# A change to a kernel

A Trainium2 kernel in raw Bass. Each change is traced through the code before it is run; then its result is given, and at the end why.

## The inputs

From the reference program:

~~~python
D_MODEL = 1024
BATCH = 1
SEQ = 1024
DEPTH = 2
DEC_BATCH = 1
DEC_SEQ = 64
PAST_LEN = 1024
CHUNK = 64
D_MIX = D_MODEL
A_WIDTH = D_MIX // 2
A_BLOCKS = 8
A_BLOCK_W = A_WIDTH // A_BLOCKS
CONV_W = 4
LRU_C = 8.0
B_HEAD_DIM = 64
B_WIDTH = D_MIX // 4
B_HEADS = B_WIDTH // B_HEAD_DIM
IDX_HEADS = 8
IDX_DIM = 32
TOPK_MAX = 256
C_HALF = 32
C_HEAD_DIM = 2 * C_HALF
C_WIDTH = D_MIX // 4
C_HEADS = C_WIDTH // C_HEAD_DIM
Q_BLOCK = 128
EPS = 1e-6
IN_SIZES = (A_WIDTH, A_WIDTH, B_WIDTH, B_WIDTH, B_WIDTH, B_WIDTH, IDX_HEADS * IDX_DIM, IDX_DIM, IDX_HEADS,
            C_WIDTH, C_WIDTH, C_WIDTH, C_WIDTH)
D_IN = sum(IN_SIZES)
kernel_name = 'hybrid_rglru_dsa_diffattn_stream_step'
~~~

The reference program's inputs, by name, type and shape:

~~~text
x_prompt: float32 [1, 1024, 1024]
x_sample: float32 [1, 64, 1024]
cache_a_conv: float32 [2, 1, 3, 512]
state_a_h: float32 [2, 1, 512]
cache_b_k: float32 [2, 1, 1024, 4, 64]
cache_b_v: float32 [2, 1, 1024, 4, 64]
cache_b_kidx: float32 [2, 1, 1024, 32]
cache_c_k: float32 [2, 1, 1024, 4, 64]
cache_c_v: float32 [2, 1, 1024, 4, 64]
norm_pre: float32 [2, 1024]
norm_post: float32 [2, 1024]
w_in: float32 [2, 1024, 3368]
w_out: float32 [2, 1024, 1024]
a_conv_w: float32 [2, 4, 512]
a_conv_b: float32 [2, 512]
a_rg_w: float32 [2, 8, 64, 64]
a_rg_b: float32 [2, 512]
a_in_w: float32 [2, 8, 64, 64]
a_in_b: float32 [2, 512]
a_lambda: float32 [2, 512]
c_lam_q1: float32 [2, 32]
c_lam_k1: float32 [2, 32]
c_lam_q2: float32 [2, 32]
c_lam_k2: float32 [2, 32]
c_subln: float32 [2, 64]
~~~

## The kernel

This version passes the check below. Parts that the changes do not touch are left out, as marked.

~~~python
import concourse.bass as bass
from concourse import mybir
from contextlib import ExitStack
DEPTH = 2
P = 128
DM = 1024
KT = DM // P
NPR, NSA = 1024, 64
N = NPR + NSA
NT = 9
SAMPLE = NT - 1
PAST = 1024
AW = 512
AJ = AW // P
TAPS = 4
AXW = (TAPS - 1) + NPR + (TAPS - 1) + NSA
ACW = AXW - (TAPS - 1)
AS0 = NPR + TAPS - 1
HB, DB = 4, 64
HC, DC = 4, 64
CHALF = 32
HI, DI = 8, 32
TOPK = 256
EPS = 1e-6
LRU_C = 8.0
BW = 256
UW = 256
BANK = 512
LOWEST = -3.4028234663852886e38
MASKED = -1e30
UNITS = ["iq", "ik", "ax0", "ax1", "cq", "bq", "ag0", "ag1", "ck", "bk", "cv", "bg", "cg", "bv"]
RING = 2
C_CONVW, C_CONVB, C_RB, C_IB, C_LAM, C_BUF, C_H0 = 0, 16, 20, 24, 28, 32, 44
C_GPRE, C_INIT, C_LAMV, C_SUB = 48, 56, 58, 58 + 4 * CHALF
C_N = C_SUB + DC
def rows(t):
    return P if t < SAMPLE else NSA
def width(t):
    return P * (t + 1) if t < SAMPLE else PAST + NSA
def pieces(w):
    return [(c, min(BANK, w - c)) for c in range(0, w, BANK)]
def even_pieces(w):
    n = -(-w // BANK)
    return [(w // n * i, BANK * i, w // n) for i in range(n)]
TOKENS = [(0, 384), (384, 384), (768, 320)]
FBANKS = 4
GATE = [(0, 364), (364, 364), (728, 363)]
TMG = {u: [(0, 2), (2, 4), (4, 6), (6, 8), (8, 9)] for u in UNITS[10:13]}
TMG[UNITS[13]] = [(0, 2), (2, 4), (4, 5), (5, 6), (6, 7), (7, 8), (8, 9)]
GATES_AT = [3, 6, 9, 12]
ROOT_AT = 16
SCORED = [t for t in range(NT) if width(t) > TOPK]
# ... lines 53 to 56 left out
SCW = _at
IXW = SCW // 2 + N
ORDER = [7, SAMPLE, 6, 0, 1, 2, 3, 4, 5]
BITS = 31
SPLITS = [6, 2, BITS - 8]
SHARED = 10
ACT_TILES = [6, 7, SAMPLE]
DVE_TILES = [t for t in SCORED if t not in ACT_TILES]
ND = len(DVE_TILES)
NS = len(SCORED)
COUNTS_AT = [0, 0, 1, 2, 2, 3, 4, 4, 5, 6]
FIRST_PROJ = 0
QUOTA = {0: (2, 3), 1: (2, 2), 2: (2, 2), 3: (3, 2), 4: (2, 2), 5: (2, 2), 6: (2, 1)}
YTR = 2
NARROW_MIX = (1, 3)
LATE, NEXT_LATE = ORDER[-1], ORDER[-2]
EARLY_X = [[0, 1, 2], [t for t in range(3, NT) if t not in ORDER[-2:]]]
NARROW_END = 7
FIRST_X = 3
EARLY_LOWS = 4
ROWS_AT = {-1: [("tm", "bv", 2), ("tm", "bv", 3)], 0: [("tm", "bv", 4)], 1: [("tm", "bv", 5), ("tm", "bv", 6)]}
LAST_ROWS = sum(ROWS_AT.values(), [])
def units_of(t, kind):
    return 2 if t == SAMPLE else 4
ATT = [(t, kind, h) for t in ORDER for kind in "CB" for h in range(units_of(t, kind))]
NTH = [ORDER.index(t) for t, _, _ in ATT]
FIRST = [NTH.index(n) for n in range(NT)] + [len(ATT)]
FIRST_B = [FIRST[n] + units_of(ORDER[n], "C") for n in range(NT)]
def maps_of(i):
    t, kind, _ = ATT[i]
    return 2 if kind == "C" else 1
def paired(i):
    return i == 0 or (i < len(ATT) and maps_of(i) == maps_of(i - 1) == 2)
def last_map(n, kind):
    i = (FIRST_B[n] if kind == "C" else FIRST[n + 1]) - 1
    return ("qk", i, maps_of(i) - 1)
def proj_steps(t):
    return KT if t == SAMPLE else 2 * KT
def mix_place(n):
    return 1 if n in NARROW_MIX else 2 if n == NT - 1 else 0
def same_place(n):
    return [m for m in range(n) if mix_place(m) == mix_place(n)]
# ... lines 99 to 106 left out
    def scores(i):
        if not begun[0] <= i < len(units):
            return []
        begun[0] = i + 1
        return [[("qk", i, m)] + ([("qk2", i, m)] if units[i][0] == SAMPLE else []) + [("exp", i, m)]
                for m in range(maps_of(i))]
# ... lines 113 to 188 left out
    def mm(u, s, p):
        return [("mm", u, s, p, k) for k in range(KT)]
    def between(products, at):
        new = []
        for k, product in enumerate(products):
            new += [("xt", at[k])] if k in at else []
            new.append(product)
        return new
# ... lines 197 to 202 left out
    def after_piece(done):
        new = []
        for late, parts in enumerate(((0,), (1,), (2,))):
            if done - late in GATES_AT:
                j = GATES_AT.index(done - late)
                new += [("ga", j, g, p) for p in parts for g in range(2)]
        if done == ROOT_AT:
            new.append(("root",))
        return new
# ... lines 212 to 241 left out
KPIECES = [(u, s, p) for u in ("ck", "bk") for s in range(2) for p in range(len(TOKENS))]
STAGE = 384
def moved(n):
    return sum(4 if u == "ck" else 2 for k, (u, _, _) in enumerate(KPIECES[:n]) if k % 2 == n % 2)
def put(n):
    return sum(4 if u == "ck" else 1 for k, (u, _, _) in enumerate(KPIECES[:n]) if k % 2 == n % 2)
STEPS = schedule()
FRONT = front()
STACKED = [n for n in range(NT) if ORDER[n] != SAMPLE]
PAD_C_AT = [FIRST_B[n] if ORDER[n] != SAMPLE else FIRST[n] + 1 for n in range(NT - 1)] + [None]
MAPS = [s for s in STEPS if s[0] == "qk"]
SLOT = {k: n for n, k in enumerate(MAPS)}
RINGJOB = {k: n for n, k in enumerate([("fm",) + s[1:4] if s[0] == "mm" else s for s in FRONT + LAST_ROWS
                                       if s[0] in ("ga", "tm") or (s[0] == "mm" and s[4] == 0)])}
RINGBANK = {k: 2 + k[2] % 2 if k[:2] == ("tm", "bv") else (n + 2) % FBANKS for k, n in RINGJOB.items()}
RINGNTH = {k: sum(RINGBANK[j] == RINGBANK[k] for j in list(RINGJOB)[:n]) for k, n in RINGJOB.items()}
RINGLAST = [max((k for k in RINGJOB if RINGBANK[k] == b), key=RINGJOB.get) for b in range(FBANKS)]
XJOB = {k: n for n, k in enumerate([s for s in FRONT if s[0] in ("xt", "iw", "iqs", "ix", "ixr")])}
UNIT_END = {u: ("fm", u, 1, 2) for u in UNITS[:10]} | {u: ("tm", u, len(TMG[u]) - 1) for u in UNITS[10:]}
UNIT_END["ik"] = ("fm", "ik", 0, 1)
IKW = N // 4
TJOB = {k: n for n, k in enumerate([s for s in STEPS if s[0] in ("tr", "ytr")])}
def halves_of(i):
    return 0 if maps_of(i) == 1 else 2 if width(ATT[i][0]) > BANK else 1
COMBINED = [0 if maps_of(i) == 1 else sum(halves_of(k) for k in range(i)) + 1 for i in range(len(ATT))]
def groups_of(i):
    return -(-(-(-width(ATT[i][0]) // P)) // 4)
def build(nc, x0, w_in, acst, gate_w, npost, w_out, ckT, kidxT, vcache,
          y, o_k, o_ik, o_v, o_conv, o_h):
    f32, bf16, i32, u16 = mybir.dt.float32, mybir.dt.bfloat16, mybir.dt.int32, mybir.dt.uint16
    ALU = mybir.AluOpType
    ACT = mybir.ActivationFunctionType
    X = mybir.AxisListType.X
    ctx = ExitStack()
    with ctx:
        f32r = mybir.dt.float32r
        room = [nc.sbuf_base]
        def region(name, cols):
            at = (room[0] + 31) // 32 * 32
            room[0] = at + 4 * cols
            return nc.alloc_sbuf_tensor_at(name, [P, cols], f32, offset=at), at
        def rounded(name, cols, at):
            return nc.alloc_sbuf_tensor_at(name, [P, cols], f32r, offset=at)
        def sb(name, cols, dt=f32):
            at = (room[0] + 31) // 32 * 32
            room[0] = at + cols * (2 if dt == bf16 else 4)
            return nc.alloc_sbuf_tensor_at(name, [P, cols], dt, offset=at)
# ... lines 289 to 342 left out
        qb = [rounded("qb_" + b, 4 * P, at)[:, :].rearrange("p (g c n) -> p g c n", g=2, c=2)
              for b, at in (("hi", at_xn + 4 * KT * DM), ("lo", at_w + 4 * 3904))]
        kraw_st = [r_q1[:, b * STAGE:(b + 1) * STAGE] for b in range(2)]
        klo_st = [rounded("klo%d" % b, STAGE, at_q0 + 4 * b * STAGE) for b in range(2)]
        gpost = r_ix[:, SCW // 2:SCW // 2 + DM]
        xres = r_sc[:, 4 * N:4 * N + DM]
        qsc = r_res[:, 0:4 * NSA].rearrange("p (c g n) -> p c g n", c=2, g=2)
        qsb = r_res[:, 8 * NSA:12 * NSA].rearrange("p (c h n) -> p c h n", c=2, h=2)
# ... lines 351 to 361 left out
        ysq = r_w[:, 2 * NT * P:2 * NT * P + DC]
        mixsq = r_w[:, :].bitcast(bf16)[:, 2 * (2 * NT * P + 1024 + DC):2 * (2 * NT * P + 1024 + DC) + DM]
        mixsq2 = mixsq.rearrange("p (s b) -> p s b", s=2)
        wg = r_res[:, :].rearrange("p (j g n) -> p j g n", j=AJ, g=2)
        res = r_res
        res2, gpost2 = (a[:, :].rearrange("p (s b) -> p s b", s=2) for a in (r_res, gpost))
        ssx, rsx = sm[:, 0:NT], sm[:, 16:16 + NT]
        iw = sm[:, 32:32 + NT * HI].rearrange("p (t h) -> p t h", t=NT)
# ... lines 370 to 378 left out
        msc, rsc = sm[:, 168:172], sm[:, 172:176]
        sso, rso, sso2 = sm[:, 176:178], sm[:, 178:180], sm[:, 180:181]
        hl = sm[:, 184:192].rearrange("p (j g) -> p j g", j=AJ)
        cvl = sm[:, 192:216].rearrange("p (j g c) -> p j g c", j=AJ, g=2)
# ... lines 383 to 389 left out
        ps = ctx.enter_context(nc.psum_tensor("ps", [P, 8 * BANK], f32))
        slot_ap = [ps[:, 0:3 * BANK], ps[:, 3 * BANK:6 * BANK]]
        tbank = ps[:, 6 * BANK:7 * BANK]
        obank = ps[:, 7 * BANK:7 * BANK + 2 * DC]
        banks = ps[:, :].rearrange("p (s b) -> p s b", b=BANK)
        mixbs = [banks[:, 2:4, :], banks[:, 4:6, :], banks[:, 0:2, :]]
        SEMS = []
        def sem(name):
            s = ctx.enter_context(nc.semaphore(name))
            SEMS.append(s)
            return s
# ... lines 401 to 407 left out
        o_filled, o_drained = sem("o_filled"), sem("o_drained")
        mix_filled, mix_drained = sem("mix_filled"), sem("mix_drained")
        x_in = [sem("x_in%d" % t) for t in range(NT)]
        cst_in, wg_zero, wg_in = sem("cst_in"), sem("wg_zero"), sem("wg_in")
# ... lines 412 to 418 left out
        dve_step, pool_step = sem("dve_step"), sem("pool_step")
# ... lines 420 to 423 left out
        qc_in, qb_in = sem("qc_in"), sem("qb_in")
        qs_ready, qp_zero = sem("qs_ready"), sem("qp_zero")
        kraw_ready, klo_ready, ksn_ready = sem("kraw_ready"), sem("klo_ready"), sem("ksn_ready")
        k_stored = [sem("k_stored0"), sem("k_stored1")]
        klo_in = [sem("klo_in0"), sem("klo_in1")]
        decay_done, gx_done = sem("decay_done"), sem("gx_done")
        m2_ready, root_ready = sem("m2_ready"), sem("root_ready")
        u_ready, h_ready, ya_ready = sem("u_ready"), sem("h_ready"), sem("ya_ready")
        hl_ready = sem("hl_ready")
        sel_ready = sem("sel_ready")
        cand_ready, act_counted = sem("cand_ready"), sem("act_counted")
        lam_s, lam_e, lam_ready = sem("lam_s"), sem("lam_e"), sem("lam_ready")
        negm_ready, comb_ready = sem("negm_ready"), sem("comb_ready")
        yh_ready, y_ready = sem("yh_ready"), sem("y_ready")
        yT_ready = sem("yT_ready")
        sso_ready, rso_ready, res_ready = sem("sso_ready"), sem("rso_ready"), sem("res_ready")
        xres_in, half_out = sem("xres_in"), sem("half_out")
        cst_next, w_next = sem("cst_next"), sem("w_next")
        end_filled, end_scaled, end_ready = sem("end_filled"), sem("end_scaled"), sem("end_ready")
        carry_sso, carry_rso, carry_mix = sem("carry_sso"), sem("carry_rso"), sem("carry_mix")
        carry_res, carry_stored = sem("carry_res"), sem("carry_stored")
        kc_in, gpost_in = sem("kc_in"), sem("gpost_in")
        wo_in, wo_in2 = sem("wo_in"), sem("wo_in2")
        stored, y_stored, ik_stored = sem("stored"), sem("y_stored"), sem("ik_stored")
        setup = ctx.enter_context(nc.semaphore("setup"))
        bits_made = ctx.enter_context(nc.semaphore("bits_made"))
        diag_made = ctx.enter_context(nc.semaphore("diag_made"))
        with nc.Block() as block:
            @block.sync
            def _(sp):
                for t in range(FIRST_X):
                    sp.dma_start(xt[t][:, :], x0[P * t:P * (t + 1), :]).then_inc(x_in[t], 16)
                    if t == 1:
                        sp.dma_start(cst[:, :], acst[0]).then_inc(cst_in, 16)
                sp.dma_start(ring[0], w_in[0, 0]).then_inc(w_ready[0], 16)
            @block.scalar
            def _(act):
                act.wait_ge(setup, 3)
                nc.scalar.activation(sm[64:P, 200:201], chunk[64:P, 0:1], ACT.Square)
# ... lines 463 to 486 left out
            def _(pool):
# ... lines 488 to 499 left out
                for h in range(2):
                    nc.gpsimd.tensor_copy(diag2[0:NSA, NSA * h:NSA * (h + 1)], diagm[0:NSA, 0:NSA])
        def on_slot(key, w=3 * BANK, r=P):
            slot = slot_ap[SLOT[key] % 2][0:r, :]
            if ATT[key[1]][0] != SAMPLE and SLOT[key] % 2:
                slot = slot[:, BANK:] if width(ATT[key[1]][0]) > BANK else ps[0:r, BANK:2 * BANK]
            return slot[:, 0:min(w, slot.shape[1])]
        def wait_filled(eng, key):
            n = SLOT[key]
            eng.wait_ge(filled[n % 2], n // 2 + 1)
        def wait_drained(eng, key):
            n = SLOT[key]
            eng.wait_ge(drained[n % 2], n // 2 + 1)
        def drains(ins, key):
            return ins.then_inc(drained[SLOT[key] % 2], 1)
        def on_ring(key, w=BANK, r=P):
            b = RINGBANK[key]
            return ps[0:r, BANK * b:BANK * b + w]
        def wait_ring_filled(eng, key):
            eng.wait_ge(ring_filled[RINGBANK[key]], RINGNTH[key] + 1)
        def wait_ring_drained(eng, key):
            eng.wait_ge(ring_drained[RINGBANK[key]], RINGNTH[key] + 1)
        def drains_ring(ins, key):
            return ins.then_inc(ring_drained[RINGBANK[key]], 1)
        def wait_unit(eng, u, s):
            for p in range(len(TOKENS)):
                wait_ring_drained(eng, ("fm", u, s, p))
        def on_x(key, w=2 * BANK, r=P):
            b = FBANKS + 2 * (XJOB[key] % 2)
            return ps[0:r, BANK * b:BANK * b + w]
        def wait_x_filled(eng, key):
            n = XJOB[key]
            eng.wait_ge(x_filled[n % 2], n // 2 + 1)
        def wait_x_drained(eng, key):
            n = XJOB[key]
            eng.wait_ge(x_drained[n % 2], n // 2 + 1)
        def drains_x(ins, key):
            return ins.then_inc(x_drained[XJOB[key] % 2], 1)
        def tokens_ready(eng):
            for key in RINGLAST:
                wait_ring_drained(eng, key)
        def sample_v(kt, kind, h):
            n = 2 * DB
            col = (0 if kind == "B" else BW) + n * h
            if kt < PAST // P:
                return vc[:, kt, col:col + n], P
            col = {"B": 0, "C": 2}[kind] * BW + n * h
            return vg[0:NSA, SAMPLE, col:col + n], NSA
# ... lines 548 to 578 left out
        def divide(dve, i, link):
# ... lines 580 to 597 left out
            if kind == "C":
                both = 4 // units_of(t, kind)
                for g in range(both):
# ... lines 601 to 604 left out
                    vec.scalar_tensor_tensor(ysq[0:r, :], yg, 1.0 / DC, yg, ALU.mult, ALU.mult,
                                             accum_out=msc[0:r, hg:hg + 1]).then_inc(yh_ready, 1)
        for layer in range(DEPTH):
            x_from = y if layer else x0
# ... lines 609 to 612 left out
            with nc.Block() as block:
                @block.sync
                def _(sp):
                    def load_next(t):
                        r0 = P * t
                        sp.dma_start(xt[t][0:rows(t), :], y[r0:r0 + rows(t), :]).then_inc(x_in[t], 16)
                    def load_unit(u):
                        if u >= RING:
                            wait_ring_filled(sp, UNIT_END[UNITS[u - RING]])
                        if UNITS[u] in ("cq", "ck"):
                            to, at = (a.rearrange("p k (s q d) -> p (k s) q d", s=2, q=4)
                                      for a in (ring[u % RING], w_in[layer, u]))
                            for q in range(4):
                                sp.dma_start(to[:, :, q, :], at[:, :, 2 * (q % 2) + q // 2, :])\
                                  .then_inc(w_ready[u % RING], 16)
                            return
                        sp.dma_start(ring[u % RING], w_in[layer, u]).then_inc(w_ready[u % RING], 16)
                    if has_prev:
                        load_unit(1)
                        r0 = P * LATE
                        sp.wait_ge(carry_res, 1)
                        sp.dma_start(y[r0:r0 + P, :], res[:, :]).then_inc(carry_stored, 16)
                    else:
                        for t in range(FIRST_X, NT):
# ... lines 637 to 677 left out
                    def cross_c(n):
                        r = rows(ORDER[n])
                        sp.wait_ge(qc_lo, 2 * STACKED.index(n) + 2)
                        for half in qc:
                            for q in range(4):
                                g, p0 = q % 2, CHALF * q
                                p1 = CHALF * (q + 1 - 2 * g)
                                sp.dma_start(half[p1:p1 + CHALF, g, :, 0:r].bitcast(f32),
                                             half[p0:p0 + CHALF, g, :, 0:r].bitcast(f32)).then_inc(qc_in, 16)
                    def cross_b(n):
                        r = rows(ORDER[n])
                        for half, ready in zip(qb, (qb_hi, qb_lo)):
                            sp.wait_ge(ready, 2 * STACKED.index(n) + 2)
                            for g in range(2):
                                sp.dma_start(half[DB * (1 - g):DB * (2 - g), g, :, 0:r].bitcast(f32),
                                             half[DB * g:DB * (g + 1), g, :, 0:r].bitcast(f32)).then_inc(qb_in, 16)
# ... lines 694 to 717 left out
                    def finish(n):
                        t = ORDER[n]
                        r, r0 = rows(t), P * t
                        if n >= 1:
                            sp.wait_ge(res_ready, n)
                        sp.dma_start(xres[0:r, :], x_from[r0:r0 + r, :]).then_inc(xres_in, 16)
                    def store(n):
                        t = ORDER[n]
                        r, r0 = rows(t), P * t
                        sp.wait_ge(res_ready, n + 1)
                        sp.dma_start(y[r0:r0 + r, :], res[0:r, :]).then_inc(y_stored, 16)
                    if has_prev:
                        sp.wait_ge(carry_stored, 16)
# ... lines 731 to 733 left out
                    for s in STEPS:
# ... lines 735 to 746 left out
                        elif s[0] == "rows" and s not in deferred:
                            if s == ended:
                                r0 = P * LATE
                                sp.wait_ge(res_ready, NT)
                                sp.dma_start(y[r0:r0 + P, 0:BANK], res[:, 0:BANK]).then_inc(y_stored, 16)
                                sp.wait_ge(end_ready, 1)
                                sp.dma_start(y[r0:r0 + P, BANK:DM], res[:, BANK:DM]).then_inc(y_stored, 16)
                                continue
                            store(s[1])
# ... lines 756 to 766 left out
                    if has_next:
                        sp.wait_ge(w_next, 16)
                        sp.wait_ge(cst_next, 16)
                        sp.wait_ge(xres_in, 16 * NT)
                    sp.wait_ge(y_stored, 16 * (NT - len(deferred) // 2 + (0 if has_next else 1)))
                    sp.wait_ge(stored, 16 * 6)
                    sp.wait_ge(ik_stored, 16)
                @block.gpsimd
                def _(pool):
                    steps = [0]
                    def link(ins):
                        steps[0] += 1
                        ins.then_inc(pool_step, 1)
                        pool.wait_ge(pool_step, steps[0])
                    def root_x(t, n):
                        r = rows(t)
                        pool.wait_ge(ss_ready, n)
                        link(nc.gpsimd.tensor_scalar(rsx[0:r, t:t + 1], ssx[0:r, t:t + 1], 1.0 / DM, EPS,
                                                     ALU.mult, ALU.add))
                        nc.gpsimd.tensor_tensor(rsx[0:r, t:t + 1], rsx[0:r, t:t + 1], mhalf[0:r, 0:1],
                                                ALU.pow).then_inc(rs_ready, 1)
                    if has_prev:
# ... lines 789 to 793 left out
                        pool.wait_ge(carry_mix, 1)
                        nc.gpsimd.tensor_tensor(res[:, :], res[:, :], xres[:, :], ALU.add).then_inc(carry_res, 1)
                        root_x(LATE, 1)
                        pool.wait_ge(carry_stored, 16)
# ... lines 798 to 910 left out
                    for s in STEPS:
# ... lines 912 to 940 left out
                            if has_next and s[1] == len(ATT) - 1:
                                for k, tt in enumerate(EARLY_X[0]):
                                    root_x(tt, base + k + 1)
                        elif s[0] == "square":
                            n = s[1]
                            r = rows(ORDER[n])
                            b = n % 2
                            pool.wait_ge(sso_ready, n + 1)
                            if ORDER[n] == SAMPLE or (n == NT - 1 and not has_next):
                                link(nc.gpsimd.tensor_tensor(sso[0:r, b:b + 1], sso[0:r, b:b + 1], sso2[0:r, :], ALU.add))
                            link(nc.gpsimd.tensor_scalar(rso[0:r, b:b + 1], sso[0:r, b:b + 1], 1.0 / DM, EPS,
                                                         ALU.mult, ALU.add))
                            nc.gpsimd.tensor_tensor(rso[0:r, b:b + 1], rso[0:r, b:b + 1], mhalf[0:r, 0:1],
                                                    ALU.pow).then_inc(rso_ready, 1)
                        elif s[0] == "rows":
                            n = s[1]
                            r = rows(ORDER[n])
                            if s == ended:
                                pool.wait_ge(end_scaled, 1)
                                pool.wait_ge(xres_in, 16 * NT)
                                nc.gpsimd.tensor_tensor(res[:, 0:BANK], res[:, 0:BANK], xres[:, 0:BANK], ALU.add)\
                                  .then_inc(res_ready, 1)
                                continue
                            pool.wait_ge(mix_drained, n + 1)
                            pool.wait_ge(xres_in, 16 * (n + 1))
                            nc.gpsimd.tensor_tensor(res[0:r, :], res[0:r, :], xres[0:r, :], ALU.add)\
                              .then_inc(res_ready, 1)
                            if has_next and n == NT - 2:
                                for k, tt in enumerate(EARLY_X[1] + [NEXT_LATE]):
                                    root_x(tt, base + len(EARLY_X[0]) + k + 1)
                @block.scalar
                def _(act):
                    def square_x(t, n, src):
                        r = rows(t)
                        if n > 1:
                            act.wait_ge(ss_ready, n - 1)
                        nc.scalar.activation(xsq[0:r, :], src[0:r, :], ACT.Square,
                                             accum_out=ssx[0:r, t:t + 1]).then_inc(ss_ready, 1)
                    if has_prev:
                        b = (NT - 1) % 2
                        nc.scalar.activation(xsq.rearrange("p (s b) -> p s b", s=2), mixbs[mix_place(NT - 1)], ACT.Square,
                                             accum_out=sso[:, b:b + 1]).then_inc(carry_sso, 1)
                    else:
                        for t in range(NT):
# ... lines 985 to 989 left out
                    act.wait_ge(sp_e, 1)
                    nc.scalar.activation(spt[:, 1, :], spt[:, 0, :], ACT.Exp, scale=-1.0).then_inc(sp_e, 1)
                    if has_prev:
                        act.wait_ge(carry_res, 1)
                        act.wait_ge(carry_sso, 1)
                        square_x(LATE, 1, res)
                    def evac_fm(u, s, p):
                        key = ("fm", u, s, p)
# ... lines 998 to 1044 left out
                        else:
                            scale = {"cq": CHALF ** -0.5, "bq": DB ** -0.5}.get(u, 1.0)
                            ins = nc.scalar.activation(qk[:, QK0[u] + s, c0:c0 + cn], src, ACT.Copy, scale=scale)
                        drains_ring(ins, key)
                    def weights_out():
                        key = ("iw",)
                        wait_x_filled(act, key)
                        nc.scalar.activation(sm[:, 32:32 + SAMPLE * HI], on_x(key, SAMPLE * HI), ACT.Copy)
                        drains_x(nc.scalar.activation(sm[0:NSA, 32 + SAMPLE * HI:32 + NT * HI],
                                                      on_x(key, NT * HI)[0:NSA, SAMPLE * HI:NT * HI], ACT.Copy), key)
                    def stack_out(t, half):
                        key = ("iqs", t, half)
                        r = rows(t)
                        wait_x_filled(act, key)
                        if t in SCORED[2:] and half == 0:
                            wait_x_filled(act, ("ix", SCORED[SCORED.index(t) - 2], HI - 1))
                        src = on_x(key).rearrange("p (g n) -> p g n", g=2)[:, :, 0:2 * r]\
                            .rearrange("p g (c n) -> p g c n", c=2)
                        drains_x(nc.scalar.activation(iqs4[SCORED.index(t) % 2][:, 2 * half:2 * half + 2, :, 0:r], src,
                                                      ACT.Copy), key)
                    def relu_out(key, n):
                        wait_x_filled(act, key)
                        if n >= 2:
                            act.wait_ge(rl_used, n - 1)
                        scale = (DI ** -0.5) * (HI ** -0.5)
                        if key == ("ixr",):
                            drains_x(nc.scalar.activation(rl[n % 2][0:NSA, 0:HI * NSA], on_x(key, HI * NSA, NSA),
                                                          ACT.Relu, scale=scale), key)
                            return
                        t = key[1]
                        r, w = rows(t), min(width(t), PAST)
                        pcs = even_pieces(w)
                        cn = pcs[0][2]
                        src = on_x(key, 2 * BANK, r).rearrange("p (b n) -> p b n", b=2)[:, 0:len(pcs), 0:cn]
                        dst = rl[n % 2][0:r, 0:w].rearrange("p (b n) -> p b n", b=len(pcs))
                        drains_x(nc.scalar.activation(dst, src, ACT.Relu, scale=scale), key)
                    def gate_out(j, g, p):
# ... lines 1082 to 1102 left out
                        act.wait_ge(cvl_done, j + 1)
                        nc.scalar.activation(ax[j][:, 0:ACW], tw[b], ACT.Exp, scale=nsp8[:, j:j + 1]).then_inc(ez_ready, 1)
                        act.wait_ge(ez_ready, j + 1)
                        nc.scalar.activation(tw[b], tw[b], ACT.Tanh, scale=sp4[:, j:j + 1]).then_inc(tanh_ready, 1)
                    def rows_out(u, g):
                        key = ("tm", u, g)
# ... lines 1109 to 1124 left out
                    def count_out(b):
                        act.wait_ge(cand_ready, b + 1)
                        for t in ACT_TILES:
                            c, r = SCORED.index(t), rows(t)
                            nc.scalar.activation(unsel[t][0:r, :], sc[t][0:r, :], ACT.Sign, scale=-1.0,
                                                 bias=cb.bitcast(f32)[0:r, c:c + 1],
                                                 accum_out=cnt[0:r, c:c + 1]).then_inc(act_counted, 1)
                    n = 0
                    for s in FRONT:
                        if s[0] == "mm" and s[4] == KT - 1:
                            evac_fm(s[1], s[2], s[3])
                        elif s[0] == "root":
                            act.wait_ge(m2_ready, AJ)
                            nc.scalar.activation(tall, tall, ACT.Sqrt, scale=-1.0).then_inc(root_ready, 1)
                        elif s[0] == "iw":
                            weights_out()
# ... lines 1141 to 1153 left out
                    for s in STEPS:
                        if s in deferred:
                            continue
                        if s[0] == "exp":
# ... lines 1158 to 1164 left out
                            ins = nc.scalar.activation(ex[2 * (i % 2) + m][0:r, 0:w], on_slot(("qk", i, m), w, r), ACT.Exp,
                                                       bias=negm[0:r, c:c + 1], accum_out=den[0:r, c:c + 1])
                            drains(ins, ("qk", i, m))
                            nmap += 1
# ... lines 1169 to 1182 left out
                        elif s == ("rows", NT - 2):
                            if has_next:
                                for k, tt in enumerate(EARLY_X[1]):
                                    act.wait_ge(x_in[tt], 16 if has_prev else 32)
                                    square_x(tt, base + len(EARLY_X[0]) + k + 1, xt[tt])
                                act.wait_ge(res_ready, NT - 1)
                                square_x(NEXT_LATE, base + NT - 1, res)
                        elif s == ("div", len(ATT) - 1) and has_next:
                            for k, tt in enumerate(EARLY_X[0]):
                                act.wait_ge(x_in[tt], 16 if has_prev else 32)
                                square_x(tt, base + k + 1, xt[tt])
                        elif s[0] == "square":
                            n = s[1]
                            r = rows(ORDER[n])
                            halves = n == NT - 1 and not has_next
                            if not halves:
                                act.wait_ge(mix_filled, n + 1)
                            mixb = mixbs[mix_place(n)]
                            if n >= 1:
                                act.wait_ge(sso_ready, n)
                            if n >= 2:
                                act.wait_ge(rso_ready, n - 1)
                            if halves:
                                act.wait_ge(end_filled, 1)
                                nc.scalar.activation(mixsq2[:, 0, :], mixb[:, 0, :], ACT.Square,
                                                     accum_out=sso2[:, :])
                                act.wait_ge(mix_filled, n + 1)
                                nc.scalar.activation(mixsq2[:, 1, :], mixb[:, 1, :], ACT.Square,
                                                     accum_out=sso[:, n % 2:n % 2 + 1]).then_inc(sso_ready, 1)
                                continue
                            if ORDER[n] == SAMPLE:
                                act.wait_ge(y_stored, 16 * n)
                                nc.scalar.activation(res2[0:r, 1, :], mixb[NSA:P, 1, :], ACT.Copy).then_inc(half_out, 1)
                                nc.scalar.activation(mixsq2[0:r, 0, :], mixb[0:r, 0, :], ACT.Square,
                                                     accum_out=sso[0:r, n % 2:n % 2 + 1])
                                act.wait_ge(half_out, 1)
                                nc.scalar.activation(mixsq2[0:r, 1, :], res2[0:r, 1, :], ACT.Square,
                                                     accum_out=sso2[0:r, :]).then_inc(sso_ready, 1)
                                continue
                            nc.scalar.activation(mixsq2[0:r, :, :], mixb[0:r, :, :], ACT.Square,
                                                 accum_out=sso[0:r, n % 2:n % 2 + 1]).then_inc(sso_ready, 1)
                @block.vector
                def _(dve):
                    steps = [0]
                    def link(ins):
                        steps[0] += 1
                        ins.then_inc(dve_step, 1)
                        dve.wait_ge(dve_step, steps[0])
# ... lines 1231 to 1241 left out
                    def scale_x(t, n, src):
                        r = rows(t)
                        dve.wait_ge(rs_ready, n)
                        vec.tensor_scalar(xt[t][0:r, :], src[0:r, :], rsx[0:r, t:t + 1], None,
                                          ALU.mult).then_inc(xs_ready, 1)
                    if not has_prev:
                        scale_x(0, 1, xt[0])
                    for t in range(NT):
                        if not has_prev and t + 1 < 3:
                            scale_x(t + 1, t + 2, xt[t + 1])
                        if has_prev and t == 3:
                            b = (NT - 1) % 2
                            dve.wait_ge(carry_rso, 1)
                            vec.scalar_tensor_tensor(res2[:, :, :], mixbs[mix_place(NT - 1)], rso[:, b:b + 1],
                                                     gpost2[:, :, :], ALU.mult, ALU.mult).then_inc(carry_mix, 1)
                        if has_prev and t == LATE:
                            scale_x(LATE, 1, res)
                        r = rows(t)
                        key = ("xt", t)
                        wait_x_filled(dve, key)
                        src = on_x(key, DM).rearrange("p (k n) -> p k n", k=KT)[:, :, 0:r]
                        g = cst[:, C_GPRE:C_GPRE + KT].unsqueeze(2).to_broadcast([P, KT, r])
                        drains_x(vec.tensor_tensor(xnT[:, :, P * t:P * t + r], src, g, ALU.mult), key)
# ... lines 1265 to 1355 left out
                    def count(bound, tiles, op=ALU.is_ge):
                        for t in tiles:
                            c = SCORED.index(t)
                            b = bound if isinstance(bound, float) else bound[0:rows(t), c:c + 1]
                            ins = vec.tensor_scalar(unsel[t][0:rows(t), :], sc[t][0:rows(t), :], b, None,
                                                    op, ALU.add, accum_out=cnt[0:rows(t), c:c + 1])
                        return ins
# ... lines 1363 to 1375 left out
                    def search(first, rounds):
                        for b in range(first, first + rounds):
                            link(count(cb.bitcast(f32), SCORED))
                            link(vec.tensor_scalar(kb, cnt, float(TOPK), float(2 ** (BITS - 1 - b)),
                                                   ALU.is_lt, ALU.mult))
                            if b + 1 < BITS:
                                link(vec.scalar_tensor_tensor(cb, kb, bits[:, b + 1:b + 2], cb,
                                                              ALU.bitwise_or, ALU.bitwise_xor))
                            else:
                                link(vec.tensor_tensor(cb, cb, kb, ALU.bitwise_xor))
# ... lines 1386 to 1450 left out
                    for c, t in enumerate(SCORED):
                        r, w = rows(t), width(t)
                        ins = vec.tensor_scalar(unsel[t][0:r, :], sc[t][0:r, :], thr[0:r, c:c + 1], None,
                                                ALU.is_gt, ALU.add, accum_out=cnt[0:r, c:c + 1])
                    link(ins)
                    link(vec.tensor_scalar(need, cnt, -1.0, float(TOPK), ALU.mult, ALU.add))
# ... lines 1457 to 1470 left out
                    for s in STEPS:
# ... lines 1472 to 1478 left out
                                wait_drained(dve, MAPS[nmap - 4])
                            vec.tensor_reduce(negm[0:r, c:c + 1], on_slot(s, w, r), X, ALU.max, negate=True)\
                               .then_inc(negm_ready, 1)
                            nmap += 1
                        elif s[0] == "tr":
                            if ATT[s[1]][1] == "B":
                                evac_pT(dve, vec.tensor_copy, s[1], s[2])
                        elif s[0] == "comb":
                            combine(dve, link, s[1], first[s[1]])
                        elif s[0] == "div":
                            divide(dve, s[1], link)
                            if has_next and s[1] == len(ATT) - 1:
                                for k, tt in enumerate(EARLY_X[0]):
                                    scale_x(tt, base + k + 1, xt[tt])
                        elif s[0] == "rows" and s not in deferred:
                            n = s[1]
                            r = rows(ORDER[n])
                            mixb = mixbs[mix_place(n)]
                            dve.wait_ge(rso_ready, n + 1)
                            if n == 0:
                                dve.wait_ge(gpost_in, 16)
                            else:
                                dve.wait_ge(y_stored, 16 * n)
                            if s == ended:
                                scale = rso[:, n % 2:n % 2 + 1]
                                vec.scalar_tensor_tensor(res2[:, 0, :], mixb[:, 0, :], scale, gpost2[:, 0, :],
                                                         ALU.mult, ALU.mult).then_inc(end_scaled, 1)
                                link(vec.scalar_tensor_tensor(res2[:, 1, :], mixb[:, 1, :], scale, gpost2[:, 1, :],
                                                              ALU.mult, ALU.mult))
                                dve.wait_ge(xres_in, 16 * NT)
                                vec.tensor_tensor(res[:, BANK:DM], res[:, BANK:DM], xres[:, BANK:DM], ALU.add)\
                                   .then_inc(end_ready, 1)
                                continue
                            if ORDER[n] == SAMPLE:
                                for j, src in enumerate((mixb[0:r, 0, :], res2[0:r, 1, :])):
                                    ins = vec.scalar_tensor_tensor(res2[0:r, j, :], src, rso[0:r, n % 2:n % 2 + 1],
                                                                   gpost2[0:r, j, :], ALU.mult, ALU.mult)
                                ins.then_inc(mix_drained, 1)
                                continue
                            vec.scalar_tensor_tensor(res2[0:r, :, :], mixb[0:r, :, :],
                                                            rso[0:r, n % 2:n % 2 + 1], gpost2[0:r, :, :],
                                                     ALU.mult, ALU.mult).then_inc(mix_drained, 1)
                            if has_next and n == NT - 2:
                                for k, tt in enumerate(EARLY_X[1]):
                                    scale_x(tt, base + len(EARLY_X[0]) + k + 1, xt[tt])
                                scale_x(NEXT_LATE, base + NT - 1, res)
                @block.tensor
                def _(pe):
                    def wait_free(key):
                        n = SLOT[key]
                        if n >= 2:
                            pe.wait_ge(drained[n % 2], n // 2)
                    def fills(ins, key):
                        ins.then_inc(filled[SLOT[key] % 2], 1)
                    def wait_ring_free(key):
                        if RINGNTH[key]:
                            pe.wait_ge(ring_drained[RINGBANK[key]], RINGNTH[key])
                        elif has_prev and RINGBANK[key] < 2:
                            pe.wait_ge(carry_mix, 1)
                    def fills_ring(ins, key):
                        ins.then_inc(ring_filled[RINGBANK[key]], 1)
                    def wait_x_free(key):
                        n = XJOB[key]
                        if n >= 2:
                            pe.wait_ge(x_drained[n % 2], n // 2)
                    def fills_x(ins, key):
                        ins.then_inc(x_filled[XJOB[key] % 2], 1)
                    def transpose_x(t):
                        r = rows(t)
                        key = ("xt", t)
                        wait_x_free(key)
                        if not has_prev:
                            pe.wait_ge(xs_ready, t + 1)
                        elif t == LATE:
                            pe.wait_ge(xs_ready, 1)
                        for k in range(KT):
                            ins = nc.tensor.transpose(on_x(key)[:, P * k:P * k + r], xt[t][0:r, P * k:P * (k + 1)],
                                                      ident[0:r, 0:r])
                        fills_x(ins, key)
                    def unit_in(u):
                        n = UNITS.index(u)
                        loaded = [1 + 3 * (v in ("cq", "ck")) for v in UNITS[n % RING:n + 1:RING]]
                        if has_prev and n % RING == 0:
                            loaded = loaded[1:]
                        if loaded:
                            pe.wait_ge(w_ready[n % RING], 16 * sum(loaded))
                        return ring[n % RING]
# ... lines 1566 to 1592 left out
                    def head_weights():
                        key = ("iw",)
                        for p in range(2):
                            wait_ring_drained(pe, ("fm", "ik", 0, p))
                        wait_x_free(key)
                        for t in range(NT):
                            ins = nc.tensor.transpose(on_x(key)[0:rows(t), HI * t:HI * (t + 1)],
                                                      iwT[:, P * t:P * t + rows(t)], ident[0:HI, 0:HI])
                        fills_x(ins, key)
                    def stack(t, half):
                        key = ("iqs", t, half)
                        r = rows(t)
                        wait_x_free(key)
                        for g in (2 * half, 2 * half + 1):
                            rg = slice(DI * g, DI * (g + 1))
                            b0 = BANK * (g % 2)
                            for n, m in enumerate((selh, sell)):
                                ins = nc.tensor.matmul(on_x(key)[:, b0:b0 + 2 * r], m[rg, :],
                                                       iq3[n][rg, :, P * t:P * t + r], start=(n == 0), stop=(n == 1))
                        fills_x(ins, key)
                    def index(t, h):
                        key = ("ix", t, h)
                        if h == 0:
                            wait_x_drained(pe, ("iqs", t, 0))
                            wait_x_drained(pe, ("iqs", t, 1))
                        wait_x_free(key)
                        q = iqs4[SCORED.index(t) % 2][:, h % 4, h // 4, :]
                        keys = iks if t < SAMPLE else ikcs
                        for c0, b0, cn in even_pieces(min(width(t), PAST)):
                            ins = nc.tensor.matmul(on_x(key)[:, b0:b0 + cn], q, keys[:, c0:c0 + cn], start=True, stop=True)
                        fills_x(ins, key)
                    def index_rest():
                        key = ("ixr",)
                        wait_x_free(key)
                        for h in range(HI):
                            q = iqs4[SCORED.index(SAMPLE) % 2][:, h % 4, h // 4, :]
                            ins = nc.tensor.matmul(on_x(key)[:, NSA * h:NSA * (h + 1)], q, iks[:, NPR:N],
                                                   start=True, stop=True)
                        fills_x(ins, key)
# ... lines 1632 to 1699 left out
                    for s in STEPS:
# ... lines 1701 to 1813 left out
                        elif s[0] == "proj":
# ... lines 1815 to 1845 left out
                            if part == proj_steps(t) - 1:
                                ins.then_inc(mix_filled, 1)
                            elif n == NT - 1 and part == KT - 1 and not has_next:
                                ins.then_inc(end_filled, 1)
            nums = sorted(s.num for s in SEMS)
            nc.sync.sem_clear(range(nums[0], nums[-1] + 1))
            nc.all_engine_barrier()
def kernel(x_prompt, x_sample, cache_a_conv, state_a_h, cache_b_k, cache_b_v, cache_b_kidx, cache_c_k, cache_c_v,
# ... lines 1854 to 1859 left out
    L = DEPTH
# ... lines 1861 to 1868 left out
    def cols(name):
        a, n = col[name]
        return w[..., a:a + n]
# ... lines 1872 to 1879 left out
    def channels(a, n):
        return np.asarray(a).reshape(L, n, AJ, P).transpose(0, 3, 1, 2)
# ... lines 1882 to 1893 left out
    def heads_first(a):
        return np.asarray(a).reshape(L, PAST, 2, P).transpose(0, 3, 2, 1)
# ... lines 1896 to 1911 left out
    args = [nc.dram_tensor(n, a.shape, mybir.dt.float32, kind="ExternalInput").ap() for n, a in arrays.items()]
    args += [nc.dram_tensor(n, s, mybir.dt.float32, kind="ExternalOutput").ap() for n, s in outs.items()]
# ... lines 1914 to 1922 left out
    def group(g):
        s = slice(0, NPR) if g == 0 else slice(NPR, N)
        return [c(o_conv[g]), c(o_h[g]), c(o_k[0][:, None, s]), c(o_v[0][:, None, s]), c(o_ik[:, None, s]),
                c(o_k[1][:, None, s]), c(o_v[1][:, None, s])]
    return tuple([c(y[None, 0:NPR]), c(y[None, NPR:N])] + group(0) + group(1))
~~~

## The check

Each version is built for the chip and then run in the instruction-level simulator with its race detector on. The run must end, and the outputs must be finite and agree with the reference within bounds. A version can fail by a data race, a semaphore race, a deadlock, NaN or inf, wrong values, a read of memory that it has not written, or a refusal by the build. The simulator fills memory that was never written with NaN and refuses most reads of bytes that still belong to an earlier tile. The race detector takes semaphore waits and drains, with what follows from them, as order. Queue order serves between TensorE's matmuls and transposes, except in the row-tile case below; on another engine it does not order a compute instruction's write after an earlier compute instruction's read, whatever the distance. It also counts as data races, when nothing orders them, two engines on one PSUM bank and 32-partition quadrant, reads included; two matmuls from different row tiles of one tiling mode into one bank and quadrant; and two Pool instructions in which different Q7 cores both read or both write the same 16 partitions, the cores being counted from each operand's start partition. A wait on an engine's compute instruction covers its earlier compute instructions. Most reads of SBUF or PSUM bytes last written under another tensor's name are refused, padding included.

## Change 1, to the kernel above

~~~diff
--- before.py
+++ after.py
@@ -439,7 +439,7 @@
         sso_ready, rso_ready, res_ready = sem("sso_ready"), sem("rso_ready"), sem("res_ready")
         xres_in, half_out = sem("xres_in"), sem("half_out")
         cst_next, w_next = sem("cst_next"), sem("w_next")
-        end_filled, end_scaled, end_ready = sem("end_filled"), sem("end_scaled"), sem("end_ready")
+        end_filled, end_squared, end_ready = sem("end_filled"), sem("end_squared"), sem("end_ready")
         carry_sso, carry_rso, carry_mix = sem("carry_sso"), sem("carry_rso"), sem("carry_mix")
         carry_res, carry_stored = sem("carry_res"), sem("carry_stored")
         kc_in, gpost_in = sem("kc_in"), sem("gpost_in")
@@ -956,10 +956,6 @@
                             n = s[1]
                             r = rows(ORDER[n])
                             if s == ended:
-                                pool.wait_ge(end_scaled, 1)
-                                pool.wait_ge(xres_in, 16 * NT)
-                                nc.gpsimd.tensor_tensor(res[:, 0:BANK], res[:, 0:BANK], xres[:, 0:BANK], ALU.add)\
-                                  .then_inc(res_ready, 1)
                                 continue
                             pool.wait_ge(mix_drained, n + 1)
                             pool.wait_ge(xres_in, 16 * (n + 1))
@@ -1205,7 +1201,7 @@
                             if halves:
                                 act.wait_ge(end_filled, 1)
                                 nc.scalar.activation(mixsq2[:, 0, :], mixb[:, 0, :], ACT.Square,
-                                                     accum_out=sso2[:, :])
+                                                     accum_out=sso2[:, :]).then_inc(end_squared, 1)
                                 act.wait_ge(mix_filled, n + 1)
                                 nc.scalar.activation(mixsq2[:, 1, :], mixb[:, 1, :], ACT.Square,
                                                      accum_out=sso[:, n % 2:n % 2 + 1]).then_inc(sso_ready, 1)
@@ -1494,20 +1490,24 @@
                             n = s[1]
                             r = rows(ORDER[n])
                             mixb = mixbs[mix_place(n)]
-                            dve.wait_ge(rso_ready, n + 1)
+                            if s != ended:
+                                dve.wait_ge(rso_ready, n + 1)
                             if n == 0:
                                 dve.wait_ge(gpost_in, 16)
                             else:
                                 dve.wait_ge(y_stored, 16 * n)
                             if s == ended:
                                 scale = rso[:, n % 2:n % 2 + 1]
-                                vec.scalar_tensor_tensor(res2[:, 0, :], mixb[:, 0, :], scale, gpost2[:, 0, :],
-                                                         ALU.mult, ALU.mult).then_inc(end_scaled, 1)
-                                link(vec.scalar_tensor_tensor(res2[:, 1, :], mixb[:, 1, :], scale, gpost2[:, 1, :],
-                                                              ALU.mult, ALU.mult))
+                                dve.wait_ge(end_squared, 1)
+                                link(vec.tensor_tensor(res2[:, 0, :], mixb[:, 0, :], gpost2[:, 0, :], ALU.mult))
+                                dve.wait_ge(sso_ready, n + 1)
+                                link(vec.tensor_tensor(res2[:, 1, :], mixb[:, 1, :], gpost2[:, 1, :], ALU.mult))
                                 dve.wait_ge(xres_in, 16 * NT)
-                                vec.tensor_tensor(res[:, BANK:DM], res[:, BANK:DM], xres[:, BANK:DM], ALU.add)\
-                                   .then_inc(end_ready, 1)
+                                dve.wait_ge(rso_ready, n + 1)
+                                vec.scalar_tensor_tensor(res[:, 0:BANK], res[:, 0:BANK], scale, xres[:, 0:BANK],
+                                                         ALU.mult, ALU.add).then_inc(res_ready, 1)
+                                vec.scalar_tensor_tensor(res[:, BANK:DM], res[:, BANK:DM], scale, xres[:, BANK:DM],
+                                                         ALU.mult, ALU.add).then_inc(end_ready, 1)
                                 continue
                             if ORDER[n] == SAMPLE:
                                 for j, src in enumerate((mixb[0:r, 0, :], res2[0:r, 1, :])):
~~~

### Trace

1. Hunks in order.
   - Hunk 1: semaphore `end_scaled` is replaced by `end_squared`, made by the same `sem()`.
   - Hunk 2: in Pool's `rows` branch, the `s == ended` case loses its two waits, its add of `xres[:, 0:BANK]` into `res`, and its `res_ready` increment. Only `continue` is left.
   - Hunk 3: ScalarE's first half square (PSUM bank 0 of `mixb`, accumulator `sso2`) now increments `end_squared`.
   - Hunk 4: on VectorE the `rso_ready` wait is skipped at the top for `ended`. The products with `gpost2` now come first, one per bank, both linked. Then two `scalar_tensor_tensor` apply `scale` and add `xres`. VectorE increments `res_ready`, then `end_ready`.

2. Names and semaphore counts. `end_scaled` had one printed increment (VectorE) and one printed wait (Pool), and both are gone. The definition of `ended` is left out. The uses show it as the `rows` step of n = NT-1 = 8 in the layer without a next one, with `r0 = P * LATE`, where LATE = ORDER[8] = 5 and rows(5) = 128. `end_squared` is appended to SEMS, so the `sem_clear` range covers it. It is raised once and waited for at 1 once, so it is clean at the clear.

3. First access: does `link(vec.tensor_tensor(res2[:, 0, :], mixb[:, 0, :], gpost2[:, 0, :], ALU.mult))` meet another engine on its bank? mix_place(8) is 2, so `mixb` is `banks[:, 0:2, :]`, banks 0 and 1. TensorE raises `end_filled` at part KT-1 = 7 and `mix_filled` at part 15. ScalarE waits `end_filled` for 1 before it squares bank 0, and `end_squared` rises when that square completes. VectorE waits for that, so both TensorE's fill of bank 0 and ScalarE's read of it are behind it. The matmul lines of "proj" are left out, but the printed ScalarE read of bank 0 after `end_filled` already takes bank 0 as finished at that point. ScalarE then touches bank 1 only. TensorE's remaining parts fill bank 1, a different bank, which the Trainium skill's PSUM page allows at the same time.

4. Second access: bank 1. ScalarE waits `mix_filled` for 9, squares bank 1 and increments `sso_ready`. VectorE has `dve.wait_ge(sso_ready, n + 1)`, which is 9. Each square step increments `sso_ready` once, n = 0 to 8, nine in all (the carry has its own `carry_sso`). Value 9 therefore means the last square is complete and, through it, the last matmul. No engine is left on bank 1, so this closes.

5. Was the removed early `rso_ready` wait guarding the write of `res` too? Its earlier readers are the store of n = 7, and before that Pool's add for n = 7. `dve.wait_ge(y_stored, 16 * n)` stays, at 128. Eight stores of 16 each are issued for n = 0 to 7, so 128 means that the DMA of row step 7 has finished reading `res`. That store waited `res_ready` for 8, which is Pool's add. ScalarE's use of `res2[0:r, 1, :]` belongs to SAMPLE, n = 1, whose result was stored long before. The write after read is ordered.

6. Operands of the product. `gpost2` is a view of `r_ix`. VectorE waited `gpost_in` for 16 at n = 0, and it has used the same view for every step since. One input is PSUM and one SBUF, which keeps to the limit of one PSUM tensor input per VectorE instruction; the output is fp32 in SBUF. Shapes are 128 by 512 on all three.

7. Same-engine read after write. The skill's VectorE page warns that the pipeline flush does not make such a read safe. Both products go through `link`, which increments `dve_step` and waits for it. The later reads of `res[:, 0:BANK]` and `res[:, BANK:DM]` therefore follow complete writes. `res2` and `res` are both `r_res`, so the tensor name agrees too.

8. Final instructions. `scale` is `rso[:, 0:1]`, since 8 % 2 = 0. Pool's square branch for n = 8 waits `sso_ready` for 9, adds `sso2` and `sso`, links, scales, links, and takes the power with `rso_ready` reaching 9. VectorE waits `rso_ready` for n + 1 = 9 directly before the first use. The old value in that column, from n = 6, is not used, because `scale` is only an access pattern until then. Pool's read of `sso2` is covered: waiting on the second square covers the first.

9. `xres`: SyncE's `finish(8)` waits `res_ready` for 8, then loads, and VectorE waits `xres_in` for 144 = 16 * 9. All nine loads are needed for that count, so the data has landed. The in-place form has `res` as output and in0 at the same addresses, element by element. `scale` is a `[128, 1]` SBUF scalar and `xres` the second SBUF tensor. All start at partition 0, so no quadrant mismatch arises. The two instructions touch disjoint columns, so they need no order between them.

10. Semaphore race: `res_ready` now has two sources, Pool for 1 to 8 and VectorE for the ninth. Could VectorE's increment meet a wait for 8 in place of Pool's? VectorE's increment follows `y_stored` at 128, which follows the store that waited for 8. It also follows `xres_in` at 144, which follows `finish(8)` waiting for 8. ScalarE's wait of NT - 1 exists only with `has_next`. So the ninth increment is ordered after Pool's eighth and after the printed waits for it. SyncE's `sp.wait_ge(res_ready, NT)` takes 9.

11. The stores. SyncE sends columns 0:512 after `res_ready` 9, raised by the first final instruction. It sends columns 512:1024 after `end_ready` 1, raised by the second. VectorE writes nothing into `res` after these. The closing `y_stored` count of NT + 1 = 10 transfers is unchanged: eight plus two.

12. Deadlock. VectorE's chain at n = 8 needs `y_stored` 128, `end_squared`, `sso_ready` 9, `xres_in` 144 and `rso_ready` 9. ScalarE's square needs TensorE and earlier counts. Pool's square needs ScalarE. `finish(8)` needs Pool's eighth `res_ready`. None of these waits for VectorE's `ended` step. Pool, no longer waiting on the two removed counts, simply runs to its end, and its last `rso_ready` increment is awaited by VectorE. The schedule function is left out, but the old version already waited for `rso_ready` 9 at this place, which is later than the new earlier waits.

13. Values. Old: (mix * rs) * g + x. New: (mix * g) * rs + x. The same product in another order, differing only in fp32 rounding. With `has_next`, `s != ended` keeps the old wait; in that layer the deferred step is untouched.

14. Weighing: no fault was found. The riskiest new access is VectorE's read of bank 0 before the norm is known, while TensorE and ScalarE are still at bank 1. `dve.wait_ge(end_squared, 1)` closes it. The shared `res_ready` comes next and is closed by `y_stored` at 128 and `xres_in` at 144. The forecast is that the version passes; the left-out "proj" lines and the definition of `ended` are the remaining uncertainty.

Verdict before the run: it passes the check (chance of passing: 92 in 100).

### Result

The version passed the check.

## Why change 1 passed

A near version failed with a data race:

~~~text
PsumBankConflict: PSUM bank conflict (core 0): DVE READ(ps) and the earlier Activation READ(ps) both use PSUM bank 0, partitions 0-31, and nothing orders them: the earlier instruction is Activation instruction #943 and engine DVE is only synchronized with Activation instructions through #942.
Prior Instruction I-9436 : ACT Activation wait:S[end_filled]>=1 out=[dt.bfloat16@r_w_56_set+6784:[[8832, 128], [1, 512]], dt.float32@sm_68_set+180:[[256, 128], [1, 1]]] in=[dt.float32@ps_set:[[4096, 128], [1, 512]], 0, 1, 0] func=ActivationFunctionType.Square 
[cut]
~~~

From that version to this one:

~~~diff
--- before.py
+++ after.py
@@ -440,5 +440,5 @@
         xres_in, half_out = sem("xres_in"), sem("half_out")
         cst_next, w_next = sem("cst_next"), sem("w_next")
-        end_filled, end_ready = sem("end_filled"), sem("end_ready")
+        end_filled, end_squared, end_ready = sem("end_filled"), sem("end_squared"), sem("end_ready")
         carry_sso, carry_rso, carry_mix = sem("carry_sso"), sem("carry_rso"), sem("carry_mix")
         carry_res, carry_stored = sem("carry_res"), sem("carry_stored")
@@ -1202,5 +1202,5 @@
                                 act.wait_ge(end_filled, 1)
                                 nc.scalar.activation(mixsq2[:, 0, :], mixb[:, 0, :], ACT.Square,
-                                                     accum_out=sso2[:, :])
+                                                     accum_out=sso2[:, :]).then_inc(end_squared, 1)
                                 act.wait_ge(mix_filled, n + 1)
                                 nc.scalar.activation(mixsq2[:, 1, :], mixb[:, 1, :], ACT.Square,
@@ -1499,7 +1499,7 @@
                             if s == ended:
                                 scale = rso[:, n % 2:n % 2 + 1]
-                                dve.wait_ge(end_filled, 1)
+                                dve.wait_ge(end_squared, 1)
                                 link(vec.tensor_tensor(res2[:, 0, :], mixb[:, 0, :], gpost2[:, 0, :], ALU.mult))
-                                dve.wait_ge(mix_filled, n + 1)
+                                dve.wait_ge(sso_ready, n + 1)
                                 link(vec.tensor_tensor(res2[:, 1, :], mixb[:, 1, :], gpost2[:, 1, :], ALU.mult))
                                 dve.wait_ge(xres_in, 16 * NT)
~~~

The place most easily broken is VectorE's early read of `mixb`, PSUM banks 0 and 1, which now comes before the norm is known. ScalarE squares the same banks, and a second engine on one bank and quadrant counts as a conflict even when both only read. The check states this, and the Trainium skill's PSUM page reports read against read as a collision on trn2.

In the passing version `dve.wait_ge(end_squared, 1)` holds the bank 0 product until ScalarE's first square is complete, since that square carries the increment. `dve.wait_ge(sso_ready, n + 1)`, value 9, does the same for bank 1.

The near version waited on `end_filled` and `mix_filled`, which TensorE raises. They order VectorE after the matmuls but leave it level with ScalarE, which waits on the same two. The message names the pair: a DVE read of `ps` in bank 0 and ScalarE's I-9436, the Square waiting `end_filled`. By the code, the bank 1 pair had the same gap; the printed part of the message does not show it.

Before the change, the top `dve.wait_ge(rso_ready, n + 1)` protected both banks, because Pool's norm follows both squares.

The trace in hindsight. The forecast was right. Steps 3 and 4 decided it: `end_squared` clears bank 0 of ScalarE and `sso_ready` at 9 clears bank 1. The recounts hold: nine squares, `y_stored` 128, `xres_in` 144, ten final transfers. The pass settles the doubt about the nine `res_ready` increments from two engines and the in-place final instructions in the simulator. Steps 2, 3, 11 and 12 leaned on left-out lines: the definition of `ended`, the "proj" matmuls, the definition of `deferred` (empty in this layer if the count is ten) and the schedule.

To carry over. When a PSUM read is moved ahead of a wait, check that something still orders it with the other engine's reads of that bank and quadrant, and not only after the matmul that filled it.
